# A change to a kernel

A Trainium2 kernel in Tile. Each change is traced through the code before it is run; then its result is given, and at the end why.

## The inputs

From the reference program:

~~~python
D_MODEL = 2048
BATCH = 1
SEQ = 256
DEPTH = 1
CTX_LEN = 256
GRID_W = 64
MLA_HEADS = 8
MLA_Q_RANK = 512
MLA_KV_RANK = 512
MLA_NOPE = 128
MLA_ROPE = 64
MLA_V = 128
MLA_QK = MLA_NOPE + MLA_ROPE
ROPE_BASE = 10000.0
Q_BLOCK = 128
DN_HEADS = 8
DN_DK = 128
DN_DV = 128
DN_CONV = 3
DN_CHUNK = 64
FFN_HIDDEN = 5504
FFN_CONV = 3
EPS = 1e-6
IN_SPLITS = (MLA_Q_RANK, MLA_KV_RANK, MLA_ROPE,
             DN_HEADS * DN_DK, DN_HEADS * DN_DK, DN_HEADS * DN_DV, DN_HEADS * DN_DV,
             2 * DN_HEADS, 2 * DN_HEADS, D_MODEL, D_MODEL)
IN_WIDTH = sum(IN_SPLITS)
kernel_name = 'hybrid_mla_gdn_convglu_dit'
_drawn_inputs = setup_inputs
def setup_inputs(seed: int = 0) -> dict:
    key = jax.random.key(seed)
    ks = jax.random.split(key, 32)
    L, D, H = DEPTH, D_MODEL, DN_HEADS
    f32 = jnp.float32
    def nrm(i, shape, scale):
        return jax.random.normal(ks[i], shape, f32) * scale
    def gain(i, n):
        return 1.0 + 0.01 * jax.random.normal(ks[i], (L, n), f32)
    dt = jnp.exp(jax.random.uniform(ks[20], (L, 2, H), f32, math.log(1e-3), math.log(1e-1)))
    dt_bias = dt + jnp.log(-jnp.expm1(-dt))
    a_log = jnp.log(jax.random.uniform(ks[21], (L, 2, H), f32, 1.0, 16.0))
    return {
        'x': nrm(0, (BATCH, SEQ, D), 1.0),
        'c': nrm(1, (BATCH, D), 1.0),
        'ctx': nrm(2, (BATCH, CTX_LEN, D), 1.0),
        'c_ctx': nrm(3, (D,), 1.0),
        'w_ada': nrm(4, (L, D, 6 * D), 0.5 * D ** -0.5),
        'b_ada': nrm(5, (L, 6 * D), 0.01),
        'norm_mix': gain(6, D),
        'w_in': nrm(7, (L, D, IN_WIDTH), D ** -0.5),
        'q_a_norm': gain(8, MLA_Q_RANK),
        'w_q_b': nrm(9, (L, MLA_Q_RANK, MLA_HEADS * MLA_QK), MLA_Q_RANK ** -0.5),
        'kv_a_norm': gain(10, MLA_KV_RANK),
        'w_kv_b': nrm(11, (L, MLA_KV_RANK, MLA_HEADS * (MLA_NOPE + MLA_V)), MLA_KV_RANK ** -0.5),
        'q_norm': gain(12, MLA_QK),
        'k_norm': gain(13, MLA_QK),
        'w_o_mla': nrm(14, (L, MLA_HEADS * MLA_V, D), (MLA_HEADS * MLA_V) ** -0.5),
        'dn_conv': nrm(15, (L, DN_CONV, DN_HEADS * (2 * DN_DK + DN_DV)), DN_CONV ** -0.5),
        'dn_a_log': a_log,
        'dn_dt_bias': dt_bias,
        'dn_o_norm': gain(16, DN_DV),
        'w_o_dn': nrm(17, (L, DN_HEADS * DN_DV, D), (DN_HEADS * DN_DV) ** -0.5),
        'w_out': nrm(18, (L, D, D), D ** -0.5),
        'norm_ffn': gain(19, D),
        'w_ffn_up': nrm(22, (L, D, 2 * FFN_HIDDEN), D ** -0.5),
        'ffn_conv': nrm(23, (L, FFN_CONV, FFN_HIDDEN), FFN_CONV ** -0.5),
        'w_ffn_down': nrm(24, (L, FFN_HIDDEN, D), FFN_HIDDEN ** -0.5),
    }
def setup_inputs(seed=0):
    import zlib
    import numpy as np
    out = dict(_drawn_inputs(seed))
    spreads = {}
    factors = {'ctx': 3.594,
     'b_ada': 5.844,
     'norm_mix': 8.0,
     'q_a_norm': 29.332,
     'w_q_b': 4.249,
     'kv_a_norm': 30.094,
     'q_norm': 24.539,
     'k_norm': 28.008,
     'dn_a_log': 2.811,
     'dn_o_norm': 33.951,
     'norm_ffn': 37.729}
    for name, (base, spread) in spreads.items():
        noise = np.random.default_rng([zlib.crc32(name.encode()), seed]).standard_normal(out[name].shape)
        drawn = base * np.exp(spread * noise) if base else spread * noise
        out[name] = jnp.asarray(drawn.astype(out[name].dtype))
    for name, factor in factors.items():
        out[name] = (out[name] * factor).astype(out[name].dtype)
    return out
~~~

## The kernel

This version passes the check below. Parts that the changes do not touch are left out, as marked.

~~~python
from contextlib import ExitStack
import concourse.bass as bass
import concourse.tile as tile
from concourse import mybir
from concourse.masks import make_identity
from concourse._compat import with_exitstack
F32 = mybir.dt.float32
F32R = mybir.dt.float32r
AF = mybir.ActivationFunctionType
ALU = mybir.AluOpType
AX = mybir.AxisListType
PSUM = bass.MemoryType.PSUM
DRAM = bass.MemoryType.DRAM
P = 128
D = 2048
KD = D // P
T = 256
HEADS = 8
FF = 5504
NFF = FF // P
EPS = 1e-6
NEG = -1.0e9
N1 = 3
G3 = 96 + 256 * N1
GR = 1024
GH = 512
NR = 5
NH = 6
AD = 0.55
GD0 = 2
SC = 7500
ON = 3000
CA = 3000
# ... lines 34 to 46 stand in the diff
SCALE = 192.0 ** -0.5
@with_exitstack
def hybrid_block(ctx: ExitStack, tc: tile.TileContext, io, dbg=None):
    nc = tc.nc
    act, dve, pool, sync = nc.scalar, nc.vector, nc.gpsimd, nc.sync
    class Ordered:
        def __init__(self, engine):
            self.engine, self.pinned = engine, False
        def __getattr__(self, name):
            f = getattr(self.engine, name)
            def issue(*a, **k):
                i = f(*a, **k)
                if self.pinned:
                    tc.keep_in_program_order(i)
# ... lines 61 to 67 stand in the diff
    ad = ctx.enter_context(pool_("ad", 1))
    hp = ctx.enter_context(pool_("hp", 1))
    wr = ctx.enter_context(pool_("wr", 2))
    psm = ctx.enter_context(tc.tile_pool(name="psm", bufs=4, space=PSUM))
    psa = ctx.enter_context(tc.tile_pool(name="psa", bufs=4, space=PSUM))
    dram = ctx.enter_context(tc.tile_pool(name="dram", bufs=1, space=DRAM))
    def dump(name, ap):
        if dbg is not None and name in dbg:
            sync.dma_start(dbg[name], ap)
    ident = const.tile([P, P], F32, name="ident")
    make_identity(nc, ident)
    ones = const.tile([P, 1], F32, name="ones")
    dve.memset(ones, 1.0)
    onesr = const.tile([P, P], F32R, name="onesr")
# ... lines 82 to 96 stand in the diff
        act.copy(hi, raw)
        dve.tensor_tensor(out=lo, in0=raw, in1=hi, op=ALU.subtract)
    def raw_w(src):
        n = src.shape[1]
        raw = wr.tile([P, GR], F32, tag="raw", name="raw", bufs=NR)[:, :n]
        sync.dma_start(raw, src)
        return raw
    def load_w(src):
        g = []
        for o in range(0, src.shape[1], GR):
            raw = raw_w(src[:, o : min(o + GR, src.shape[1])])
            for i in range(0, raw.shape[1], GH):
                n = min(GH, raw.shape[1] - i)
                hi = wp.tile([P, GH], F32R, tag="whi", name="whi", bufs=NH)[:, :n]
                lo = wp.tile([P, GH], F32R, tag="wlo", name="wlo", bufs=NH)[:, :n]
                split(raw[:, i : i + n], hi, lo)
                g.append((hi, lo))
        return lambda o, m=P: tuple(w[:, o % GH : o % GH + m] for w in g[o // GH])
    def lazy_w(src):
        cur = [None, None]
        def W(o, m=P):
            if cur[0] != o // GR:
                cur[:] = o // GR, load_w(src[:, o // GR * GR : min(o // GR * GR + GR, src.shape[1])])
            return cur[1](o % GR, m)
        return W
    def mm_hl(ps, M, w, x, first, last):
        hi, lo = w
        xf = x.rearrange("p a b -> p (a b)")
        if last and not first:
            pe.matmul(ps[:M, :T], lo, x[:, 0, :], start=False, stop=False)
            pe.matmul(ps[:M, :], hi, xf, start=False, stop=True)
        else:
            pe.matmul(ps[:M, :], hi, xf, start=first, stop=False)
            pe.matmul(ps[:M, :T], lo, x[:, 0, :], start=False, stop=last)
    def col_sum(out, x, w, start=True, stop=True):
        for j in range(4):
            js = slice(32 * j, 32 * j + 32)
            pe.matmul(out[js], x[:, js], w, start=start, stop=stop)
    def rsq(pl, out, in_, n):
        pool.tensor_tensor(out=out, in0=in_, in1=half.broadcast_to([P, n]), op=ALU.pow)
    def row_diag(pl, r, n):
        rh = pl.tile([P, n], F32R, tag="rb_h", name="rb_h")
        rl = pl.tile([P, n], F32, tag="rb_l", name="rb_l")
        dve.tensor_copy(rh, r)
        dve.tensor_tensor(out=rl, in0=r, in1=rh, op=ALU.subtract)
        idb = ident.unsqueeze(1).broadcast_to([P, n, P])
        dgs = []
        for v in (rh, rl):
            dg = pl.tile([P, n, P], F32R, tag="rb_d", name="rb_d", bufs=2)
            dve.tensor_tensor(out=dg, in0=idb, in1=v.unsqueeze(2).broadcast_to([P, n, P]), op=ALU.mult)
            dgs.append(dg)
        return dgs
    def row_spread(ps, dgs, n):
        for k, dg in enumerate(dgs):
            pe.matmul(ps[:, : n * P], onesr, dg.rearrange("p a b -> p (a b)"), start=k == 0, stop=k == 1)
    def row_bcast(pl, ps, r, n):
        row_spread(ps, row_diag(pl, r, n), n)
    class Rms:
        def __init__(self, pl, K, ns):
            self.pl, self.K, self.n, self.k = pl, K, 2 * ns, 0
            self.ss = psa.tile([P, 4], F32, tag="aux", name="ss")
        def add(self, *xs):
            sq = self.pl.tile([P, 2, T], F32, tag="sq", name="sq")
            for s, x in enumerate(xs):
                act.activation(sq[:, s], x, AF.Square)
            self.add_sq(sq)
        def add_sq(self, sq):
            sqf = sq.rearrange("p a b -> p (a b)")
            for t in range(self.n):
                col_sum(self.ss[:, t : t + 1], sqf[:, t * P : (t + 1) * P], ones[:, 0:1], self.k == 0 and t == 0, self.k == self.K - 1 and t == self.n - 1)
            self.k += 1
        def finish(self, mul, out):
            n, pl = self.n, self.pl
            ms = pl.tile([P, 4], F32, tag="ms", name="ms", bufs=1)[:, :n]
            dve.tensor_scalar(out=ms, in0=self.ss[:, :n], scalar1=mul, scalar2=EPS, op0=ALU.mult, op1=ALU.add)
            rsq(pl, ms, ms, n)
            bc_ps = psa.tile([P, 512], F32, tag="aux", name="bc_ps")
            for t in range(n):
                pe.matmul(bc_ps[:, t * P : t * P + P], ms[:, t : t + 1].broadcast_to([P, P]), ident, start=True, stop=True)
            if out is not None:
                act.copy(out.rearrange("p a b -> p (a b)"), bc_ps[:, : n * P])
            return bc_ps
    def rms_bcast(pl, K, src, mul, out):
        r = Rms(pl, K, len(src(0)))
        for k in range(K):
            r.add(*src(k))
        r.finish(mul, out)
    class Side:
        def __init__(self, gen):
            self.gen, self.owed = gen, 0
        def __call__(self, ns):
            self.owed += ns
            while self.gen is not None and self.owed > 0:
                cost = next(self.gen, None)
                if cost is None:
                    self.gen = None
                else:
                    self.owed -= cost
        def finish(self):
            self(1 << 60)
    adaT = const.tile([P, 64], F32, name="adaT")
    def ada_rest():
        def load(i):
            w = wr.tile([P, GR], F32, tag="raw", name="rawa", bufs=NR)
            c, n = divmod(i, 32)
            sync.dma_start(w, io["wada2"][c, (n // 16 + c) % 2, n % 16])
            return w
        parts = ad.tile([P, 2, 16], F32, name="parts")
        half, ahead = None, load(0)
        for i in range(128):
# ... lines 207 to 214 stand in the diff
            dve.tensor_tensor_reduce(out=w, in0=w, in1=sch, scale=1.0, scalar=0.0, op0=ALU.mult, op1=ALU.add, accum_out=parts[:, h, j : j + 1])
            if n == 31:
                cs = slice(16 * c, 16 * c + 16)
                dve.tensor_tensor(out=adaT[:, cs], in0=parts[:, 0], in1=parts[:, 1], op=ALU.add)
                dve.tensor_tensor(out=adaT[:, cs], in0=adaT[:, cs], in1=bada[:, 32 + 16 * c : 48 + 16 * c], op=ALU.add)
                ada.done = c + 1
# ... lines 221 to 227 stand in the diff
    pa = pA.enter_context(pool_("pa", 1))
    pA2 = ctx.enter_context(ExitStack())
    pa2 = pA2.enter_context(pool_("pa2", 2))
    scb = pa.tile([P, 2, D], F32, name="scb")
    shs = pa.tile([P, KD, 2], F32, name="shs")
# ... lines 233 to 239 stand in the diff
    sc = const.tile([P, KD, 2], F32, name="sc")
    dve.scalar_tensor_tensor(out=sc, in0=th, scalar=1.0, in1=cv, op0=ALU.add, op1=ALU.mult)
    dve.tensor_scalar(out=sc, in0=sc, scalar1=0.5, scalar2=None, op0=ALU.mult)
    dve.scalar_tensor_tensor(out=b1, in0=bada[:, 16:32], scalar=1.0, in1=nmix, op0=ALU.add, op1=ALU.mult)
    csf = pa.tile([P, KD, 32], F32, name="csf")
    pool.memset(csf, 0.0)
# ... lines 246 to 264 stand in the diff
        for m in range(4):
            for j in range(4):
                pe.matmul(amp[32 * j : 32 * j + 32, :T], csf[:, 4 * m + j], raws[m][:, j * T : j * T + T], start=m == 0, stop=m == 3)
        row = pa2.tile([P, T], F32, tag="row", name="row", bufs=1)
        oact.copy(row, amp[:, :T])
        return amp, row
    def mod_cols(p, scale, amp, row):
        for j in range(2):
            col_sum(amp[:, T + 2 * j : T + 2 * j + 2], row[:, j * P : (j + 1) * P], sel[:, :2])
        for j in range(2):
            k = slice(2 * p + j, 2 * p + j + 1)
            out, mul, add = (aas, nmix[:, k], b1[:, k]) if scale else (shs, 1.0, bada[:, k])
# ... lines 277 to 307 stand in the diff
        for s, xs in enumerate((xl, xc)):
            odve.scalar_tensor_tensor(out=H[s][:, k, 1], in0=xs[:, k], scalar=shs[:, k, s : s + 1], in1=H[s][:, k, 0], op0=ALU.add, op1=ALU.subtract)
    def first_mm(k, gh, gl, a, b):
        for j, (o, m) in list(enumerate(FW))[a:b]:
            hi, lo = gh[:, o : o + m], gl[:, o : o + m]
            for s in range(2):
                ps = first_ps[j][:m, s * T : s * T + T]
                pe.matmul(ps, hi, H[s][:, k, 0], start=k == 0 and s == 0, stop=False)
                pe.matmul(ps, hi, H[s][:, k, 1], start=False, stop=False)
# ... lines 317 to 415 stand in the diff
        dump(f"h{s}", H[s].bitcast(F32))
    def gather(ps, M, out, scale=None):
        act.copy(out, ps[:M, T:])
        dve.tensor_tensor(out=out, in0=ps[:M, :T], in1=out, op=ALU.add)
    pA2.close()
    krd = mid.tile([96, 2, T], F32, tag="krd", name="krd")
    pX = ctx.enter_context(ExitStack())
    dkx = pX.enter_context(pool_("px", 1, "right")).tile([P, 2 * N1, 2, T], F32, name="dkx")
    act.copy(krd.rearrange("p a b -> p (a b)"), first_ps[0][:96])
    for j in range(2 * N1):
        dst = dkx[:, j].rearrange("p a b -> p (a b)")
        if j % 2:
            act.copy(dst, first_ps[1 + j])
        else:
            dve.tensor_copy(dst, first_ps[1 + j])
    pA.close()
    wp = ctx.enter_context(pool_("wp", 2))
    pB = ctx.enter_context(ExitStack())
    pb = pB.enter_context(pool_("pb", 1))
    def proj(src, segs, side=lambda c: None):
        W = load_w(src)
        pss = [psm.tile([P, 512], F32, tag="mm", name="mmp") for _ in segs]
        for k in range(KD):
            for ps, s in zip(pss, segs):
                mm_hl(ps, P, W(k * P), H[s][:, k], k == 0, k == KD - 1)
            side(353 * len(segs))
        return pss
    gd = mid.tile([P, 8, 16], F32, name="gd")
    EG = pb.tile([P, 4, 2, 8, 64], F32, name="EG")
    pG = ctx.enter_context(ExitStack())
    pg = pG.enter_context(pool_("pg", 1))
    pg2 = pG.enter_context(pool_("pg2", 2))
    g2 = pg.tile([96, 8, 2, 64], F32, name="g2")
    for s in range(2):
        kv = krd[64:96, s]
        act.copy(g2[64:96, 4 * s : 4 * s + 4, 0], kv.rearrange("p (s i) -> p s i", i=64))
        act.copy(g2[64:96, 4 * s : 4 * s + 4, 1], kv[:, ::-1].rearrange("p (s i) -> p s i", i=64))
    gps = psa.tile([P, 8, 32], F32, tag="aux", name="gps")
    for st in range(8):
        pe.transpose(gps[:, st], g2[64:96, st].rearrange("p a b -> p (a b)"), ident[64:96, 64:96])
    for d in range(2):
        dve.tensor_copy(gd[64 * d : 64 * d + 64], gps[64 * d : 64 * d + 64, :, 16 * d : 16 * d + 16])
    xg = pg.tile([P, 8, 8], F32, name="xg")
    dve.tensor_tensor(out=xg, in0=gd[:, :, 0:8], in1=off["dt_bias"].unsqueeze(1).broadcast_to([P, 8, 8]), op=ALU.add)
    ax = pg.tile([P, 8, 8], F32, name="ax")
    dve.scalar_tensor_tensor(out=ax, in0=xg, scalar=-1.0, in1=xg, op0=ALU.mult, op1=ALU.max)
    u = pg.tile([P, 8, 8], F32, name="ux")
    act.activation(u, ax, AF.Exp, scale=-1.0)
    u2 = pg.tile([P, 8, 8], F32, name="u2x")
    dve.tensor_scalar(out=u2, in0=u, scalar1=2.0, scalar2=None, op0=ALU.add)
    dve.reciprocal(out=u2, in_=u2)
    z = pg.tile([P, 8, 8], F32, name="zx")
    dve.tensor_tensor(out=z, in0=u, in1=u2, op=ALU.mult)
    w2 = pg.tile([P, 8, 8], F32, name="w2x")
    dve.tensor_tensor(out=w2, in0=z, in1=z, op=ALU.mult)
    pl = pg.tile([P, 8, 8], F32, name="plx")
    dve.tensor_scalar(out=pl, in0=w2, scalar1=1.0 / 15, scalar2=None, op0=ALU.mult)
    for n in (13, 11, 9, 7, 5, 3):
        dve.scalar_tensor_tensor(out=pl, in0=pl, scalar=1.0 / n, in1=w2, op0=ALU.add, op1=ALU.mult)
    dve.scalar_tensor_tensor(out=pl, in0=pl, scalar=1.0, in1=z, op0=ALU.add, op1=ALU.mult)
    dve.tensor_scalar(out=xg, in0=xg, scalar1=0.0, scalar2=None, op0=ALU.max)
    dve.scalar_tensor_tensor(out=xg, in0=pl, scalar=2.0, in1=xg, op0=ALU.mult, op1=ALU.add)
    ea = pg.tile([P, 8], F32, name="ea")
    act.activation(ea, off["a_log"], AF.Exp)
    g = pg.tile([P, 8, 8], F32, name="gx")
    dve.scalar_tensor_tensor(out=g, in0=xg, scalar=-1.0, in1=ea.unsqueeze(1).broadcast_to([P, 8, 8]), op0=ALU.mult, op1=ALU.mult)
# ... lines 482 to 485 left out
    msk = vectors(pg, "masks", MASKS)
# ... lines 487 to 500 left out
    split(g, ghl[:, 0], ghl[:, 1])
# ... lines 502 to 504 left out
    dve.tensor_copy(identr, ident)
    mnegr = pg.tile([P, 8, 64], F32R, name="mnegr")
    dve.tensor_copy(mnegr, m_neg.unsqueeze(1).broadcast_to([P, 8, 64]))
    E = hp.tile([P, 8, 8, 64], F32, tag="x16", name="E")
    mle64 = msk["m_le64"]
    for st in range(8):
        B = [pg2.tile([P, 8, 64], F32R, tag=f"B{n}", name="B") for n in range(2)]
        for n in range(2):
            dve.tensor_tensor(out=B[n], in0=mle64.unsqueeze(1).broadcast_to([P, 8, 64]),
                              in1=ghl[:, n, st].unsqueeze(2).broadcast_to([P, 8, 64]), op=ALU.mult)
# ... lines 515 to 519 left out
        dve.tensor_tensor(out=E[:, st], in0=E[:, st], in1=beta[:, st].unsqueeze(2).broadcast_to([P, 8, 64]), op=ALU.mult)
# ... lines 521 to 543 left out
    dve.tensor_scalar(out=conv, in0=off["dn_conv"].rearrange("p (f w) -> p f w", w=3), scalar1=0.5, scalar2=None, op0=ALU.mult)
# ... lines 545 to 552 left out
    def dn_silu(x, f, ns, tag):
        y, t = dn_conv(x, f, ns)
        dve.scalar_tensor_tensor(out=y, in0=t, scalar=1.0, in1=y, op0=ALU.add, op1=ALU.mult)
        sq = pb.tile([P, ns, T], F32, tag=tag, name="sqk")
        act.activation(sq, y, AF.Square)
        return y, sq
    def dn_norm(sq, ns, post):
        n = 2 * ns
        sp = psa.tile([P, 4], F32, tag="aux", name="sp")
        sqf = sq.rearrange("p a b -> p (a b)")
        for c in range(n):
            col_sum(sp[:, c : c + 1], sqf[:, c * P : (c + 1) * P], ones[:, 0:1])
# ... lines 565 to 568 left out
    def dn_scale(y, dgs, ns, dst):
        bp = psa.tile([P, 512], F32, tag="aux", name="bp")
        row_spread(bp, dgs, 2 * ns)
        for s in range(ns):
            dve.tensor_tensor(out=dst[:, 4 * s : 4 * s + 4, 0], in0=bp[:, s * T : (s + 1) * T].rearrange("p (s i) -> p s i", i=64),
                              in1=y[:, s].rearrange("p (s i) -> p s i", i=64), op=ALU.mult)
        reverse(dst, ns)
    def reverse(dst, ns):
        for s in range(ns):
            v = dst[:, 4 * s : 4 * s + 4]
            act.copy(v[:, :, 1], v[:, ::-1, 0, ::-1])
    def dn_head(h, kx, vx, qx):
# ... lines 581 to 587 left out
        yield 6000
        dgs = dn_norm(ksq, 2, 1.0)
        turn(h, VT, "v", Vs)
        yield 3800
# ... lines 592 to 595 left out
        yield 3800
# ... lines 597 to 611 left out
        yield 3400
# ... lines 613 to 621 left out
    def turn(h, src, which, scr):
        o = pb2.tile([P, 8, P], F32, tag="KE", name="KE")
        for q in range(2):
            tp = psa.tile([P, 4, P], F32, tag="aux", name="tp")
            for j in range(4):
                pe.transpose(tp[:, j], src[:, 4 * q + j].rearrange("p d i -> p (d i)"), ident)
            if which == "k":
                dve.tensor_tensor(out=o[:, 4 * q : 4 * q + 4], in0=tp,
                                  in1=kb[:, 4 * q : 4 * q + 4, h].unsqueeze(2).broadcast_to([P, 4, P]), op=ALU.mult)
            else:
                act.copy(o[:, 4 * q : 4 * q + 4], tp)
        (sync if which == "k" else act).dma_start(scr[:, :, h].rearrange("s p c -> p s c"), o)
    def head_inputs(h, side=lambda c: None):
        if h < N1:
            xs = [dkx[:, 2 * h], dkx[:, 2 * h + 1]]
        else:
            xs = []
            for w in ("wdk", "wdv"):
                pss = proj(io[w][h], (0, 1), side)
                x = pb2.tile([P, 2, T], F32, tag="cx", name="cx")
                for s in range(2):
                    gather(pss[s], P, x[:, s])
                xs.append(x)
        ps = proj(io["wdq"][h], (0,), side)[0]
# ... lines 646 to 651 left out
    def chains(*hs):
        for h in hs:
            yield from dn_head(h, *ins.pop(h))
    qax = dkx[:, 0:2].rearrange("p f s t -> p (f s) t")
    pe.pinned = True
    for heads, nxt in (((3, 0), (4, 1)), ((4, 1), (5, 2)), ((5, 2), (6,)), ((6,), (7,)), ((7,), ())):
        main = sum(5650 if h < N1 else 28200 for h in nxt) or 22600
# ... lines 659 to 664 left out
        if not nxt:
            for f in range(4):
                gather(proj(io["wqa"][f], (0,), side)[0], P, qax[:, f])
        work.finish()
    pe.pinned = False
# ... lines 670 to 672 left out
    def inverse():
# ... lines 674 to 680 left out
        yield 0
        for j in range(1, 31):
            m = 31 - j
            t = tmp[:, : 2 * j * m].rearrange("p (b c i) -> p b c i", b=2, i=m)
            dve.tensor_tensor(out=t, in0=X[:, :, 0:j, j].unsqueeze(3).broadcast_to([P, 2, j, m]),
                              in1=X[:, :, j, j + 1 :].unsqueeze(2).broadcast_to([P, 2, j, m]), op=ALU.mult)
            dve.tensor_tensor(out=X[:, :, 0:j, j + 1 :], in0=X[:, :, 0:j, j + 1 :], in1=t, op=ALU.add)
            yield 150 + 4.2 * j * m
        dve.memset(flat.rearrange("p (b x) -> p b x", b=2)[:, :, 0:1024:33], 1.0)
        xt = pi.tile([P, 32, 32], F32, name="xt")
        act.copy(xt, X[:, 0].rearrange("p c j -> p j c"))
        for g in range(4):
            gs = slice(32 * g, 32 * g + 32)
            for n, x in enumerate((xt, X[:, 0], X[:, 1])):
                sync.dma_start(Xq[n, :, g], x[gs])
        yield 1000
        pI.close()
    def off_diagonal():
# ... lines 699 to 703 left out
        def load(q):
            rs = slice(4 * q, 4 * q + 4)
            uo = pi.tile([P, 4, 32], F32, tag="uo", name="uo", bufs=2)
            sync.dma_start(uo, Uo[:, :, rs].rearrange("g j r i -> (g j) r i"))
            xd = pi.tile([P, 2, 4, 32], F32, tag="xd", name="xd", bufs=2)
            for n in range(2):
                sync.dma_start(xd[:, n], Xq[2 * n, rs].rearrange("r g j c -> (g j) r c"))
            return uo, xd
        ahead = load(0)
        yield OD
        for q in range(8):
            uo, xd = ahead
            if q < 7:
                ahead = load(q + 1)
            for n in range(2):
                src = uo if n == 0 else ip
                for g in range(4):
                    gs = slice(32 * g, 32 * g + 32)
                    act.copy(bd[n][gs, :, gs], src[gs])
# ... lines 723 to 725 left out
                if n == 0:
                    yield OC
            act.copy(uo, ip)
            act.dma_start(Xo[4 * q : 4 * q + 4].rearrange("r g c i -> (g c) r i"), uo)
            yield OC
# ... lines 731 to 743 left out
    def gate_tiles(jobs):
        for w, f, out, fin in jobs:
            W = lazy_w(io[w][f])
            ps = psm.tile([P, 512], F32, tag="mm", name="gtp")
            for k in range(KD):
                mm_hl(ps, P, W(k * P), H[0][:, k], k == 0, k == KD - 1)
                if k % 4 == 3 and k < KD - 1:
                    yield 1300
            gate_fin(ps, out, fin)
            yield 1300
    onh = mid.tile([P, 1], F32, name="onh")
    dve.tensor_scalar(out=onh, in0=off["o_norm"], scalar1=0.5, scalar2=None, op0=ALU.mult)
# ... lines 756 to 763 left out
    kvn = hp.tile([P, 4, 2, 2, T], F32R, tag="x16", name="kvn")
    qan_ = pc.tile([P, 4, 2, T], F32R, name="qan_")
    krt = pc.tile([P, 2, 512], F32R, name="krt")
    rope = vectors(pc, "rope", ROPE)
# ... lines 768 to 774 left out
    for k in range(4):
        dve.scalar_tensor_tensor(out=qax[:, k], in0=qax[:, k], scalar=qan[:, k : k + 1], in1=bq[:, 0], op0=ALU.mult, op1=ALU.mult)
        split(qax[:, k], qan_[:, k, 0], qan_[:, k, 1])
    cosT, sinT, perm = rope["cos"], rope["sin"], rope["perm"]
    qkn = pc.tile([P, 1], F32, name="qkn")
    dve.tensor_tensor(out=qkn, in0=off["qn_n"], in1=off["kn_n"], op=ALU.mult)
    krs = pn.tile([64, 2, T], F32, name="krs")
    act.activation(krs, krd[0:64], AF.Square)
    krp = psa.tile([P, 4], F32, tag="aux", name="krp")
    for t in range(4):
        col_sum(krp[:, t : t + 1], krs.rearrange("p a b -> p (a b)")[:, t * P : (t + 1) * P], ones[0:64, 0:1])
# ... lines 786 to 788 left out
    dve.tensor_scalar(out=krf[0:64], in0=krd[0:64], scalar1=off["kn_r"][0:64], scalar2=None, op0=ALU.mult)
    rp = psa.tile([64, T], F32, tag="aux", name="rp")
    pe.matmul(rp, perm[0:64, 0:64], krf[0:64, 0], start=True, stop=True)
    dve.tensor_scalar(out=perm, in0=perm, scalar1=off["qn_r"], scalar2=None, op0=ALU.mult)
# ... lines 793 to 797 left out
    split(krf.rearrange("p a b -> p (a b)"), krt[:, 0], krt[:, 1])
    kvx = pn.tile([P, 4, 2, T], F32, name="kvx")
    for f in range(4):
        pss = proj(io["wkva"][f], (0, 1))
        for s in range(2):
            gather(pss[s], P, kvx[:, f, s])
# ... lines 804 to 808 left out
    for k in range(4):
        dve.scalar_tensor_tensor(out=kvx[:, k], in0=kvx[:, k], scalar=kvan[:, k : k + 1], in1=bk, op0=ALU.mult, op1=ALU.mult)
        split(kvx[:, k], kvn[:, k, 0], kvn[:, k, 1])
# ... lines 812 to 821 left out
    def diag(r):
# ... lines 823 to 826 left out
        idb = ident.unsqueeze(1).broadcast_to([P, 4, P])
        dg = []
        for v in (rh, rl):
            d = pc2.tile([P, 4, P], F32R, tag="rb_d", name="rb_d")
            dve.tensor_tensor(out=d, in0=idb, in1=v.unsqueeze(2).broadcast_to([P, 4, P]), op=ALU.mult)
            dg.append(d)
        return dg
    def mla_project(b):
        W = lazy_w(io["wkvb"][b])
        kts, bks, sqs, dgs = [], [], [], []
        lat = [kvn[:, k].rearrange("p n a b -> p n (a b)") for k in range(4)]
        def k_head(h2):
# ... lines 839 to 842 left out
            act.activation(ksq, kps, AF.Square)
            kt = pc2.tile([P, 2, 512], F32R, tag=f"kt{h2}", name="kt")
            split(kps, kt[:, 0], kt[:, 1])
            kts.append(kt)
            sqs.append(ksq)
        def k_norm(h2):
            ks = psa.tile([P, 4], F32, tag="aux", name="ks")
            for t in range(4):
                col_sum(ks[:, t : t + 1], sqs[h2][:, t * P : (t + 1) * P], ones[:, 0:1])
            km = pc2.tile([P, 4], F32, tag="km", name="km")
            dve.scalar_tensor_tensor(out=km, in0=ks, scalar=1.0 / 192, in1=krm, op0=ALU.mult, op1=ALU.add)
            rsq(pc, km, km, 4)
            return km
        def k_scale(km, h2):
            dg = diag(km)
            yield 500
            bp = psa.tile([P, 512], F32, tag="aux", name="kbp")
            for n in range(2):
                pe.matmul(bp, onesr, dg[n].rearrange("p a b -> p (a b)"), start=n == 0, stop=n == 1)
            kbc = pc2.tile([P, 512], F32, tag=f"kbc{h2}", name="kbc", bufs=1)
            act.copy(kbc, bp)
            bks.append(kbc)
        def v_tile(t):
# ... lines 866 to 868 left out
            split(vps, V[:, t, 0], V[:, t, 1])
        def q_tile(j):
# ... lines 871 to 878 left out
            act.activation(qsq[:, j], qx, AF.Square)
            return qx
        k_head(0)
        yield 2600
        k_head(1)
        yield 2600
# ... lines 885 to 889 left out
        yield 3500
# ... lines 891 to 895 left out
        yield 2600
        W = lazy_w(io["wqb"][b])
        qts = [pc2.tile([P, 2, T], F32R, tag=f"qt{j}", name="qt") for j in range(3)]
        qsq = pc2.tile([P, 3, T], F32, tag="qsq", name="qsq", bufs=1)
        for _ in sc0:
# ... lines 901 to 903 left out
        for _ in sc1:
            pass
        yield 3500
        qx = q_tile(2)
        yield 1300
# ... lines 909 to 912 left out
        dve.scalar_tensor_tensor(out=qx, in0=qx, scalar=off["qn_r"], in1=cosT, op0=ALU.mult, op1=ALU.mult)
        dve.tensor_tensor(out=qx, in0=qx, in1=rq, op=ALU.add)
        for h2 in range(2):
            hs, ls = slice(64 * h2, 64 * h2 + 64), slice(64 - 64 * h2, 128 - 64 * h2)
            act.copy(qts[2][hs, h2], qx[hs])
            dve.tensor_tensor(out=qts[2][ls, h2], in0=qx[hs], in1=qts[2][hs, h2], op=ALU.subtract)
        qs = psa.tile([P, 2, 2], F32, tag="aux", name="qs")
        for t in range(2):
            for j in range(3):
                col_sum(qs[:, t], qsq[:, j, t * P : (t + 1) * P], off["pick"][:, 2 * j : 2 * j + 2], j == 0, j == 2)
# ... lines 923 to 927 left out
        yield 1700
    def mla_attend(b):
        kts, bks, V, qts, qm = pairs.pop(b)
# ... lines 931 to 949 left out
        def turn(h2, t):
            tp = psa.tile([P, 4, P], F32, tag="aux", name="ptp")
            for j in range(4):
                pe.transpose(tp[:, j], sx[h2, t][:, j * P : (j + 1) * P], ident)
            ts_ = slice(t * P, (t + 1) * P)
            split(tp, PTs[h2][:, :, 0, ts_], PTs[h2][:, :, 1, ts_])
# ... lines 956 to 964 left out
        yield 1300
        scores(0, 1)
        yield 1300
        turn(0, 0)
        scores(1, 0)
        yield 1800
        turn(0, 1)
        scores(1, 1)
        yield 1800
        turn(1, 0)
        values(0)
        yield 1800
        turn(1, 1)
        yield 500
        values(1)
        yield 1300
# ... lines 981 to 988 left out
    for b in range(4):
# ... lines 990 to 995 left out
        for _ in at:
# ... lines 997 to 1000 left out
    for _ in range(4 * GD0):
# ... lines 1002 to 1008 left out
    YM = hp.tile([P, HEADS, 2, T], F32R, tag="x16", name="YM")
    yraw = pd.tile([P, HEADS, T], F32, tag="o", name="yraw")
    sync.dma_start(yraw, Ys)
    split(yraw, YM[:, :, 0], YM[:, :, 1])
    dump("YM", YM.bitcast(F32))
    dump("zo", Zs)
    def branch(w, wh, f, ymat, out):
# ... lines 1016 to 1019 left out
        W = load_w(io[w][f])
        ps = psm.tile([P, 512], F32, tag="mm", name="brp")
        for k in range(HEADS):
            mm_hl(ps, P, W(k * P), ymat[:, k], k == 0, k == HEADS - 1)
            if k == 3:
                yield 1300
# ... lines 1026 to 1029 left out
        yield 1300
    gts = {}
    o = pd.tile([P, HEADS, T], F32, tag="o", name="o")
    def scan():
# ... lines 1034 to 1067 left out
        yield 0
        for n, st in enumerate(steps):
# ... lines 1070 to 1091 left out
            yield CA
            y = ps1.tile([P, HEADS, P], F32, tag="y", name="y")
            for q in range(2):
# ... lines 1095 to 1098 left out
                act.copy(y[:, h4], yp)
            if not last:
                tt = load_system(n + 1)
            yield CB
            if lat:
                op = [psm.tile([P, 4, 2, 64], F32, tag="mm", name="op") for q in range(2)]
            for q in range(2):
# ... lines 1106 to 1112 left out
                if not last:
                    for d in range(2):
# ... lines 1115 to 1118 left out
                        if first:
                            act.copy(S[:, h4, d], sp)
# ... lines 1121 to 1125 left out
            if lat:
                for d in range(2):
                    c = st if d == 0 else 3 - st
                    for q in range(2):
                        dst = o[:, 4 * q : 4 * q + 4, 64 * c : 64 * c + 64]
                        src = op[q][:, :, d] if d == 0 else op[q][:, :, d, ::-1]
                        if st < 2:
                            act.copy(dst, src)
                        else:
                            dve.tensor_tensor(out=dst, in0=src, in1=dst, op=ALU.add)
            yield CC
        pS.close()
    def o_norm():
# ... lines 1139 to 1141 left out
        for h in range(HEADS):
            sq = po.tile([P, T], F32, tag="osq", name="osq", bufs=2)
            act.activation(sq, o[:, h], AF.Square)
            for t in range(2):
                col_sum(osp[:, 2 * h + t : 2 * h + t + 1], sq[:, t * P : (t + 1) * P], ones[:, 0:1])
# ... lines 1147 to 1151 left out
        yield ON
        for q in range(4):
            bp = psa.tile([P, 512], F32, tag="aux", name="obp")
            row_bcast(po, bp, om[:, 4 * q : 4 * q + 4], 4)
            for h in (2 * q, 2 * q + 1):
                dve.tensor_tensor(out=o[:, h], in0=bp[:, (h % 2) * T : (h % 2) * T + T], in1=o[:, h], op=ALU.mult)
                split(o[:, h], YD[:, h, 0], YD[:, h, 1])
            yield ON
    def e_fill():
        for f in range(KD):
            for n in range(4):
                c = next(gates, None)
                if c is not None:
                    yield c
            yield from branch("womla", 0, f, YM, t1[:, f])
    fill = Side(e_fill())
    for c in scan():
        fill(RE * c)
        ada(ADS * c)
# ... lines 1171 to 1179 left out
    MA = hp.tile([P, 8, 2, T], F32R, tag="x16", name="MA")
    MB = pM.enter_context(pool_("pm", 1, "right")).tile([P, 8, 2, T], F32R, name="MB")
    MG = [m[:, k] for m in (MA, MB) for k in range(8)]
    for f in range(KD):
        t2 = pd3.tile([P, T], F32, tag="t2", name="t2")
        for _ in branch("wodn", 1, f, YD, t2):
            pass
        dve.tensor_tensor(out=t2, in0=t2, in1=t1[:, f], op=ALU.add)
        split(t2, MG[f][:, 0], MG[f][:, 1])
# ... lines 1189 to 1192 left out
    for f in range(KD):
        W = load_w(io["wout"][f])
        ps = psm.tile([P, 512], F32, tag="mm", name="ops")
        for k in range(KD):
            mm_hl(ps, P, W(k * P), MG[k], k == 0, k == KD - 1)
        if f % 2 == 0:
            xr = pd3.tile([P, 2, T], F32, tag="xr", name="xr")
            sync.dma_start(xr, io["xT"][:, f : f + 2])
# ... lines 1201 to 1203 left out
        sq = pd3.tile([P, T], F32, tag="t2", name="x1q")
        act.activation(sq if f else ssq[:, 0], x1[:, f], AF.Square)
        if 0 < f < KD - 1:
            dve.tensor_tensor(out=ssq[:, 0], in0=ssq[:, 0], in1=sq, op=ALU.add)
        ada(WO)
# ... lines 1209 to 1212 left out
    for v in (ssq, sq.unsqueeze(1)):
        rms.add_sq(v)
    ms = pd3.tile([P, 2], F32, tag="ms", name="ms", bufs=1)
    dve.tensor_scalar(out=ms, in0=rms.ss[:, :2], scalar1=1.0 / D, scalar2=EPS, op0=ALU.mult, op1=ALU.add)
    rsq(pd3, ms, ms, 2)
    b2 = psa.tile([P, T], F32, tag="aux", name="b2")
    for n in range(2):
        pe.matmul(b2[:, n * P : n * P + P], ms[:, n : n + 1].broadcast_to([P, P]), ident, start=True, stop=True)
    a2 = pd.tile([P, KD], F32, name="a2")
    dve.scalar_tensor_tensor(out=a2, in0=adaT[:, 32:48], scalar=1.0, in1=nffn, op0=ALU.add, op1=ALU.mult)
    H2 = hp.tile([P, KD, 2, T], F32R, tag="h", name="H2")
# ... lines 1224 to 1230 left out
    fps = {j: psm.tile([P, 512], F32, tag="mm", name="fps") for j in ffn[:4]}
    for kq in range(4):
        Ws = [load_w(io[w][f][:, kq * 512 : kq * 512 + 512]) for w, f in ffn[:4]]
# ... lines 1234 to 1243 left out
    GA = hp.tile([P, 8, 2, T], F32R, tag="x16", name="GA")
    GB = pf.tile([P, NFF - 8, 2, T], F32R, name="GB")
    glu = lambda f: GA[:, f] if f < 8 else GB[:, f - 8]
    fcv = off["ffn_conv"].rearrange("p (f w) -> p f w", w=3)
    dve.tensor_scalar(out=fcv, in0=fcv, scalar1=0.5, scalar2=None, op0=ALU.mult)
    for f in range(NFF):
        xs = []
        for w in ("wgate", "wval"):
            ps = fps.get((w, f))
            if ps is None:
                W = load_w(io[w][f])
                ps = psm.tile([P, 512], F32, tag="mm", name="fps")
# ... lines 1256 to 1268 left out
        split(y, glu(f)[:, 0], glu(f)[:, 1])
        ada(1000)
    ada.finish()
    for f in range(KD):
        ps = psm.tile([P, 512], F32, tag="mm", name="dps")
        W = load_w(io["wdown"][f])
# ... lines 1275 to 1279 left out
        sync.dma_start(io["out"][f], yx)
# ... lines 1281 to 1283 left out
VECS = [("norm_mix", 16), ("norm_ffn", 16), ("q_a_norm", 4), ("kv_a_norm", 4), ("b_ada", 96), ("dt_bias", 8), ("a_log", 8),
        ("dn_conv", 72),         ("qn_n", 1), ("kn_n", 1), ("qn_r", 1), ("kn_r", 1), ("pick", 6), ("o_norm", 1), ("ffn_conv", 3 * NFF)]
def host(i):
# ... lines 1287 to 1293 left out
    a["xT"] = np.ascontiguousarray(i["x"][0].T.reshape(KD, P, T).transpose(1, 0, 2))
    a["ctxT"] = np.ascontiguousarray(i["ctx"][0].T.reshape(KD, P, T).transpose(1, 0, 2))
    a["cv"] = np.ascontiguousarray(np.stack([col(i["c"][0]), col(i["c_ctx"])], axis=2))
    wa = i["w_ada"][0]
    q = np.arange(P)[:, None]
    a["sel"] = np.ascontiguousarray(np.concatenate([q % 32 == np.arange(2)[None], q % 32 == 0], 1).astype(np.float32))
    a["wadab"] = np.ascontiguousarray(wa[:, :D].reshape(4, 4, P, 8, T).transpose(3, 0, 2, 1, 4)).reshape(8, 4, P, 1024)
    a["wadas"] = np.ascontiguousarray(wa[:, D : 2 * D].T).reshape(KD, P, D).copy()
    nat = wa[:, D : 2 * D].reshape(2, 2, 4, P, 8, T).transpose(4, 0, 3, 1, 2, 5).reshape(8, 2, P, D)
    for p in SCP:
        a["wadas"][2 * p : 2 * p + 2] = nat[p]
    wi = i["w_in"][0]
    kr = np.concatenate([wi[:, 1024:1088], wi[:, 5184:5192], wi[:, 5200:5208], wi[:, 5192:5200], wi[:, 5208:5216]], 1)
    kv = [wi[:, o + P * h : o + P * h + P] for h in range(N1) for o in (2112, 3136)]
    a["wfirst"] = np.ascontiguousarray(np.concatenate([kr, *kv], 1)).reshape(KD, P, G3)
# ... lines 1309 to 1326 left out
    w2 = wa[:, 2 * D :].reshape(2, 1024, 4, 16, P)
# ... lines 1328 to 1356 left out
    for n, l in (("vecs", VECS), ("masks", MASKS), ("rope", ROPE)):
        a[n] = np.ascontiguousarray(np.concatenate([v[m] for m, _ in l], 1))
    return a
def kernel(**inputs):
# ... lines 1361 to 1365 left out
    io = {n[3:]: nc.dram_tensor(n, v.shape, mybir.dt.from_np(v.dtype), kind="ExternalInput").ap() for n, v in arrays.items()}
    io["out"] = nc.dram_tensor("out_0", (KD, P, T), F32, kind="ExternalOutput").ap()
    with tile.TileContext(nc) as tc:
        hybrid_block(tc, io)
    r = run_bass_kernel_spmd(nc, [arrays], core_ids=[0])
    return np.ascontiguousarray(r.results[0]["out_0"].reshape(D, T).T)[None]
~~~

## The check

Each version is built for the chip and then run in the instruction-level simulator with its race detector on. The run must end, and the outputs must be finite and agree with the reference within bounds. A version can fail by a data race, a semaphore race, a deadlock, NaN or inf, wrong values, a read of memory that it has not written, or a refusal by the build. The simulator fills memory that was never written with NaN and refuses most reads of bytes that still belong to an earlier tile. Tile gives a tile its slot at its first write; tiles of one tag take their slots in the order in which the code first writes them, while other ready work may be reordered; a deadlock over slots is found when the kernel is built.

## Change 1, to the kernel above

~~~diff
--- before.py
+++ after.py
@@ -34,13 +34,13 @@
 CB = 2000
 CC = 7000
 RE = 1.0
-ADS = 0.4
+ADS = 0.3
 OD = 8000
 OC = 4000
-WO = 500
+WO = 2000
 IK = 7000
-NW = 3
-SCP = (2, 5, 7)
+NW = 4
+SCP = (0, 2, 4, 6)
 R0 = 1.3
 R1 = 1.0
 ADB = 4000
@@ -61,7 +61,8 @@
                 return i
             return issue
     pe, oact, odve = (Ordered(e) for e in (nc.tensor, nc.scalar, nc.vector))
-    oact.pinned = odve.pinned = True
+    osync = Ordered(nc.sync)
+    oact.pinned = odve.pinned = osync.pinned = True
     def pool_(name, bufs, side="left"):
         return tc.tile_pool(name=name, bufs=bufs, side=side, reuse_waits="tile")
     const = ctx.enter_context(pool_("const", 1))
@@ -82,15 +83,15 @@
     dve.tensor_copy(onesr, ones.broadcast_to([P, P]))
     half = const.tile([P, 1], F32, name="half")
     dve.memset(half, -0.5)
-    def vectors(pl, name, names):
+    def vectors(pl, name, names, queue=sync):
         t = pl.tile([P, io[name].shape[1]], F32, name=name)
-        sync.dma_start(t, io[name])
+        queue.dma_start(t, io[name])
         pos, d = 0, {}
         for nm, n in names:
             d[nm] = t[:, pos : pos + n]
             pos += n
         return d
-    off = vectors(const, "vecs", VECS)
+    off = vectors(const, "vecs", VECS, act)
     nmix, nffn, qan, kvan = off["norm_mix"], off["norm_ffn"], off["q_a_norm"], off["kv_a_norm"]
     bada = off["b_ada"]
     def split(raw, hi, lo):
@@ -207,8 +208,12 @@
             c, n = divmod(i, 32)
             h, j = (n // 16 + c) % 2, n % 16
             if h != half:
+                for _ in range(2 if i else 0):
+                    yield 1300
                 half, sch = h, ad.tile([P, GR], F32, tag="sch", name="sch")
                 sync.dma_start(sch, Sc[h])
+                for _ in range(4):
+                    yield 1300
             w = ahead
             if i < 127:
                 ahead = load(i + 1)
@@ -221,7 +226,6 @@
             yield 1300
     pH = ctx.enter_context(ExitStack())
     ph = pH.enter_context(pool_("ph", 1, "right"))
-    H = [pl.tile([P, KD, 2, T], F32R, tag="h", name=f"h{s}") for s, pl in enumerate((hp, ph))]
     xl = hp.tile([P, KD, T], F32, tag="x16", name="xl")
     mid = ctx.enter_context(pool_("mid", 1))
     pA = ctx.enter_context(ExitStack())
@@ -233,7 +237,7 @@
     aas = pa.tile([P, KD, 2], F32, name="aas")
     b1 = pa.tile([P, KD], F32, name="b1")
     cv = pa.tile([P, KD, 2], F32, name="cv")
-    sync.dma_start(cv, io["cv"])
+    act.dma_start(cv, io["cv"])
     xc = pa.tile([P, KD, T], F32, name="xc")
     th = pa.tile([P, KD, 2], F32, name="cth")
     act.activation(th, cv, AF.Tanh, scale=0.5)
@@ -246,19 +250,18 @@
     for s in range(2):
         dve.tensor_copy(csf[:, :, s], sc[:, :, s])
     sel = pa.tile([P, 3], F32, name="sel")
-    sync.dma_start(sel, io["sel"])
-    def spread(s):
-        for q in range(4):
-            bp = psm.tile([P, 4, P], F32, tag="mm", name="scp")
-            for j in range(4):
-                pe.matmul(bp[:, j], sc[:, 4 * q + j, s : s + 1].broadcast_to([P, P]), ident, start=True, stop=True)
-            (oact.copy if s else odve.tensor_copy)(scb[:, s, q * 512 : q * 512 + 512], bp.rearrange("p a b -> p (a b)"))
+    act.dma_start(sel, io["sel"])
+    def spread(s, q):
+        bp = psm.tile([P, 4, P], F32, tag="mm", name="scp")
+        for j in range(4):
+            pe.matmul(bp[:, j], sc[:, 4 * q + j, s : s + 1].broadcast_to([P, P]), ident, start=True, stop=True)
+        (oact.copy if s else odve.tensor_copy)(scb[:, s, q * 512 : q * 512 + 512], bp.rearrange("p a b -> p (a b)"))
     Sc = dram.tile([2, P, GR], F32, name="Sc")
     def load_shift(p):
         raws = []
         for m in range(4):
             raws.append(wr.tile([P, GR], F32, tag="raw", name="raw", bufs=NR))
-            sync.dma_start(raws[m], io["wadab"][p, m])
+            osync.dma_start(raws[m], io["wadab"][p, m])
         return raws
     def mod_mm(raws):
         amp = psa.tile([P, T + 4], F32, tag="aux", name="amp")
@@ -277,31 +280,31 @@
             oact.activation(out[:, 2 * p + j], amp[:, T + 2 * j : T + 2 * j + 2], AF.Identity, bias=add, scale=mul)
     def load_scale(k):
         w = pa2.tile([P, D], F32, tag="wt", name="wt", bufs=NW)
-        sync.dma_start(w, io["wadas"][k])
+        osync.dma_start(w, io["wadas"][k])
         return w
     scm = {}
     def scale_dot(k, s):
-        junk = wts[k]
         if s == 0:
             scm[k] = pa2.tile([P, 2], F32, tag="scm", name="scm")
-            junk = pa2.tile([P, D], mybir.dt.bfloat16, tag="sq", name="junk")
+        junk = ad.tile([P, D], mybir.dt.bfloat16, tag="sch", name="junk")
         odve.tensor_tensor_reduce(out=junk, in0=wts[k], in1=scb[:, s], scale=1.0, scalar=0.0, op0=ALU.mult, op1=ALU.add, accum_out=scm[k][:, s : s + 1])
     def scale_fin(k):
         oact.activation(aas[:, k], scm.pop(k), AF.Identity, bias=b1[:, k : k + 1], scale=nmix[:, k : k + 1])
     def load_first(k):
         gr = pa2.tile([P, G3], F32, tag="gr", name="gr", bufs=3)
-        sync.dma_start(gr, io["wfirst"][k])
+        osync.dma_start(gr, io["wfirst"][k])
         return gr
     def first_hi(k):
         g = [pa2.tile([P, G3], F32R, tag=n, name=n) for n in ("gh", "gl")]
         oact.copy(g[0], grs[k])
         return g
     def h_prep(k, gh, gl):
-        if k:
+        late = k and k % 2 == 0 and k // 2 in SCP
+        if late:
             odve.tensor_tensor(out=gl, in0=grs.pop(k), in1=gh, op=ALU.subtract)
         for s, xs in enumerate((xl, xc)):
             odve.scalar_tensor_tensor(out=xs[:, k], in0=xs[:, k], scalar=aas[:, k, s : s + 1], in1=(bc if k else bcp)[:, s], op0=ALU.mult, op1=ALU.mult)
-        if k == 0:
+        if not late:
             odve.tensor_tensor(out=gl, in0=grs.pop(k), in1=gh, op=ALU.subtract)
         for s, xs in enumerate((xl, xc)):
             oact.activation(H[s][:, k, 0], xs[:, k], AF.Identity, bias=shs[:, k, s : s + 1], scale=1.0)
@@ -317,99 +320,95 @@
                 pe.matmul(ps, lo, H[s][:, k, 0], start=False, stop=k == KD - 1 and s == 1)
     FW = [(0, 96)] + [(96 + P * j, P) for j in range(2 * N1)]
     bc = pa.tile([P, 2, T], F32, name="bc")
-    wts = {0: load_scale(0)}
+    wts, shifts, grs = {}, {}, {}
+    def load(*what):
+        for kind, n in what:
+            d, f = {"w": (wts, load_scale), "s": (shifts, load_shift), "g": (grs, load_first)}[kind]
+            d[n] = f(n)
+    load(("w", 0))
     for q in range(4):
         ks = slice(4 * q, 4 * q + 4)
-        sync.dma_start(xl[:, ks], io["xT"][:, ks])
-        sync.dma_start(xc[:, ks], io["ctxT"][:, ks])
-    shift = load_shift(0)
-    grs = {}
-    for k in range(3):
-        grs[k] = load_first(k)
-        if k < 2:
-            wts[k + 1] = load_scale(k + 1)
+        osync.dma_start(xl[:, ks], io["xT"][:, ks])
+        osync.dma_start(xc[:, ks], io["ctxT"][:, ks])
+    load(("w", 1), ("s", 0), ("g", 0), ("g", 1), ("w", 2))
     pe.pinned = True
     pss = psa.tile([P, 512], F32, tag="aux", name="pss")
-    sqs = {}
-    def square(k, s, e):
-        if k not in sqs:
-            sqs[k] = pa2.tile([P, 2, 2, T], F32, tag="sq", name="sq")
-        x = (xl, xc)[s][:, k : k + 2]
+    Sq = ph.tile([P, KD, 2, T], F32, tag="h", name="sq")
+    def square(s, e, a, b):
+        x = (xl, xc)[s][:, a:b]
         if e is oact:
-            e.activation(sqs[k][:, :, s], x, AF.Square)
+            e.activation(Sq[:, a:b, s], x, AF.Square)
         else:
-            e.tensor_tensor(out=sqs[k][:, :, s], in0=x, in1=x, op=ALU.mult)
-    def square_sum(k):
-        sq = sqs.pop(k)
-        for j in range(2):
-            g = (k + j) % 4
-            pe.matmul(pss[32 * g : 32 * g + 32], ones.broadcast_to([P, 32]), sq[:, j].rearrange("p a b -> p (a b)"), start=k + j < 4, stop=k + j >= KD - 4)
-    spread(0)
-    for s in range(2):
-        for k in (0, 2):
-            square(k, s, oact)
-    spread(1)
-    for k in (0, 2):
-        square_sum(k)
-    scale_dot(0, 0)
-    for k in range(4, KD, 2):
-        square(k, 0, oact)
-        square(k, 1, oact if k in (6, 8) else odve)
-        square_sum(k)
-        if k == 4:
-            scale_dot(0, 1)
-    part = pa2.tile([P, 512], F32, tag="sq", name="part")
-    oact.copy(part, pss)
+            e.tensor_tensor(out=Sq[:, a:b, s], in0=x, in1=x, op=ALU.mult)
+    def square_sum(q):
+        for j in range(4):
+            pe.matmul(pss[32 * j : 32 * j + 32], ones.broadcast_to([P, 32]), Sq[:, 4 * q + j].rearrange("p a b -> p (a b)"), start=q == 0, stop=q == 3)
+    def scale_mm(p):
+        return mod_mm([wts[2 * p + m // 2][:, m % 2 * GR : m % 2 * GR + GR] for m in range(4)])
+    for q in range(4):
+        spread(0, q)
+    square(0, oact, 0, 4)
+    square(1, odve, 0, 4)
+    for q in range(2):
+        spread(1, q)
+    for q in range(1, 3):
+        square(0, oact, 4 * q, 4 * q + 4)
+        square(1, odve, 4 * q, 4 * q + 4)
+        square_sum(q - 1)
+        spread(1, q + 1)
+    square(0, oact, 12, 16)
+    square(1, odve, 12, 14)
+    square(1, oact, 14, 16)
+    for q in range(2, 4):
+        square_sum(q)
+    bcf = bc.rearrange("p a b -> p (a b)")
+    oact.copy(bcf, pss)
     msp = psa.tile([P, 4], F32, tag="aux", name="msp")
     for n in range(4):
-        col_sum(msp[:, n : n + 1], part[:, n * P : n * P + P], sel[:, 2:3])
+        col_sum(msp[:, n : n + 1], bcf[:, n * P : n * P + P], sel[:, 2:3])
     ms = pa2.tile([P, 4], F32, tag="ms", name="ms", bufs=1)
     odve.tensor_scalar(out=ms, in0=msp, scalar1=1.0 / D, scalar2=EPS, op0=ALU.mult, op1=ALU.add)
     rsq(pa2, ms, ms, 4)
-    scale_fin(0)
-    later = mod_mm(shift)
+    later = scale_mm(0)
     bc_ps = psa.tile([P, 512], F32, tag="aux", name="bc_ps")
     for n in range(4):
         pe.matmul(bc_ps[:, n * P : n * P + P], ms[:, n : n + 1].broadcast_to([P, P]), ident, start=True, stop=True)
     bcp = bc_ps.rearrange("p (a b) -> p a b", a=2)
+    mod_cols(0, True, *later)
+    later = mod_mm(shifts[0])
+    mod_cols(0, False, *later)
+    H = [hp.tile([P, KD, 2, T], F32R, tag="h", name="h0"), ph.tile([P, KD, 2, T], F32R, tag="h", name="h1")]
     hk = first_hi(0)
-    mod_cols(0, False, *later)
     h_prep(0, *hk)
     oact.copy(bc, bcp)
-    shift = load_shift(1)
-    wts[3] = load_scale(3)
-    grs[3] = load_first(3)
+    load(("s", 1), ("w", 3), ("g", 2), ("g", 3))
     first_ps = [(psm if j < 4 else psa).tile([P, 512], F32, tag="mm" if j < 4 else "aux", name="fp") for j in range(2 * N1 + 1)]
-    dots = {1: [1, 1], 2: [2, 2], 3: [3, 3], 5: [6, 6], 6: [7], 7: [7, 8], 8: [8, 9], 9: [9], 11: [12, 12], 12: [13], 13: [13]}
+    dots = {0: (2, 2), 1: (3, 3), 3: (6,), 4: (6, 7), 5: (7,), 7: (10,), 8: (10, 11), 9: (11,), 11: (14,), 12: (14, 15), 13: (15,)}
+    loads = {
+        0: "w4 w5 g4", 1: "s2 w6 g5", 2: "w7 g6 s3", 3: "g7 w8 w9", 4: "s4 w10 g8", 5: "w11 g9", 6: "g10 s5",
+        7: "g11 w12 w13", 8: "s6 w14 g12", 9: "w15 g13", 10: "g14 s7", 11: "g15",
+    }
     for k in range(KD):
-        p, later = (k + 2) // 2, None
-        if k > 1 and p < KD // 2:
-            if k % 2 == 0:
-                later = p, False, *mod_mm(shift)
-            elif p in SCP:
-                later = p, True, *mod_mm([wts[2 * p + m // 2][:, m % 2 * GR : m % 2 * GR + GR] for m in range(4)])
+        later = None
         nxt = first_hi(k + 1) if k + 1 < KD else None
-        first_mm(k, *hk, 0, 3)
-        if k == 1:
-            later = 1, False, *mod_mm(shift)
-            first_mm(k, *hk, 3, 5)
+        first_mm(k, *hk, 0, 2)
+        p = (k + 2) // 2
+        if k == 1 or k % 2 == 0 and 0 < k < KD - 2:
+            later = p, False, *mod_mm(shifts.pop(p))
+        elif k % 2 and k + 1 < KD and (k + 1) // 2 in SCP:
+            later = (k + 1) // 2, True, *scale_mm((k + 1) // 2)
+        first_mm(k, *hk, 2, 4)
         if later:
             mod_cols(*later)
-        first_mm(k, *hk, 5 if k == 1 else 3, 2 * N1 + 1)
-        for c in dots.get(k + 1, ()):
-            scale_dot(c, int(c in scm))
-        if k == 1:
-            shift = load_shift(2)
-        if k > 1 and k % 2 == 0 and k + 4 < KD:
-            shift = load_shift(k // 2 + 2)
+        first_mm(k, *hk, 4, 2 * N1 + 1)
         if k + 1 < KD:
             if k + 1 in scm:
                 scale_fin(k + 1)
             h_prep(k + 1, *(hk := nxt))
-        if k + 4 < KD:
-            wts[k + 4] = load_scale(k + 4)
-            grs[k + 4] = load_first(k + 4)
-        if k == 12:
+        for c in dots.get(k, ()):
+            scale_dot(c, int(c in scm))
+        load(*((w[0], int(w[1:])) for w in loads.get(k, "").split()))
+        if k == 13:
             tc.keep_in_program_order(act.dma_start(Sc.rearrange("h p i -> p h i"), scb[:, 0].rearrange("p (h i) -> p h i", h=2)))
     pe.pinned = False
     for s in range(2):
~~~

### Trace

**Step 1, the hunks in order.**
- Constants: `ADS`, `WO`, `NW = 4` (slots of tag `wt`), `SCP = (0, 2, 4, 6)`.
- `osync`: a pinned wrapper on the sync queue.
- `vectors` takes a queue, and `off` loads through `act`.
- `ada_rest`: extra yields around the `sch` load.
- `H` is created later; `cv` and `sel` load through `act`; `spread` takes `q`.
- Loads of `raw` in `load_shift`, and of `wt` and `gr`, go through `osync`.
- `scale_dot`: junk is always bf16, in `ad`, tag `sch`.
- `h_prep`: the `gl` subtraction moves for most k.
- Start-up: `Sq` in `ph` tag `h`, `bc` as a temporary, `scale_mm(0)`, `H` allocated after it.
- Main loop: new `dots` and `loads` tables, mod order, `Sc` store at k = 13.

**Step 2, space.** `pa2` gains one `wt` slot, 2048 * 4 = 8192 B. Tag `sq` disappears: its largest tile was 2*2*256*4 = 4096 B, two slots, 8192 B. The net is zero. `Sq` is 16*2*256*4 = 32768 B, exactly `h1`'s size. `junk` is 2048*2 = 4096 B, equal to `sch` at 1024*4.

**Step 3, `wt` slots against the pinned sync queue.** Does a load wait for a reader that stands later in the code? Tiles 0-3 fill four slots. w4 and w5 (k=0) need w0 and w1, read by `scale_mm(0)` before the loop. w6 (k=1) needs w2, whose dots (2, 2) are at k=0. w7 (k=2) needs w3, dots at k=1. w8 and w9 (k=3) need w4 and w5, read by `scale_mm(2)` in the same trip, before the loads. w10 (k=4) needs w6, dots at k=3 and k=4, again before the load. w11 (k=5) needs w7, second dot at k=5. w12 and w13 (k=7) follow `scale_mm(4)`. w14 (k=8) follows the second dot of 10, and w15 (k=9) that of 11. Every wait points backward in the code.

**Step 4, `gr` and `raw`.** `gr` has three slots. g3 needs g0, whose last reader is `grs.pop(0)` in `h_prep(0)`, before that load. In the loop g(k+4) needs g(k+1), popped in `h_prep(k+1)` earlier in the same trip; g15 at k=11 needs g12. `raw` has five slots, and each shift takes four. s1 follows `mod_mm(shifts[0])`; s2 at k=1 follows `shifts.pop(1)`; s3 at k=2 follows `pop(2)`; s4, s5, s6 and s7 at k=4, 6, 8 and 10 follow pops 3, 4, 5 and 6. `pop(7)` occurs at k=12, which is below 14. No cycle.

**Step 5, is each modulation column written before use?** Scale columns 0,1 come from `mod_cols(0, True, ...)`; 4,5, 8,9 and 12,13 from p = 2, 4, 6 at k = 3, 7, 11, before `h_prep(4)`, `h_prep(8)` and `h_prep(12)` in those trips. Columns 2, 3, 6, 7, 10, 11, 14, 15 need both dots before `scale_fin`. 2: dots at k=0, fin at k=1. 7: k=4 and 5, fin at k=6. 14: k=11 and 12, fin at k=13. 15: k=12 and 13, fin at k=14. Shift pair 1 is written at k=1 before `h_prep(2)`; pair 7 at k=12, before `h_prep(14)` at k=13. All sixteen columns of both are covered. `scm` has two slots: 6 reuses 2's after its fin at k=1, and 15 reuses 11's after its fin at k=10.

**Step 6, layout for `scale_mm`.** The host's `nat` gives slab 2p+a, with column b*1024 + c*256 + t holding row 1024a + 512b + 128c. `wts[2 * p + m // 2][:, m % 2 * GR ...]` has a = m//2 and b = m%2, so slice j is row block 4m + j, matching `csf[:, 4 * m + j]`. The host loops over the same `SCP`, so the pair 0 slabs are converted too.

**Step 7, sum of squares.** Stream 0 covers blocks 0-4, 4-8, 8-12, 12-16; stream 1 the same, the last as 12-14 and 14-16. Each `square_sum(q)` follows its squares. Quadrant j accumulates blocks 4q+j, with start only at q=0. On trn2 `first_mm` clears bits per bank and quadrant, as the Trainium skill's PSUM page states, so the four groups in `pss` do not disturb one another. `sel[:, 2:3]` takes one row per quadrant, giving the full sum. `bc` holds that copy until `oact.copy(bc, bcp)`, which comes after the `col_sum` reads and before `h_prep(1)`, the first reader of the real `bc`.

**Step 8, reuse of `Sq` by `h1`.** `H` is bound before `h_prep(0)` runs, and the closures look it up at call time. `h1`'s first write is in `h_prep(0)`; `Sq`'s last reader is `square_sum(3)`, which the `ms` chain already precedes. The slot wait looks backward.

**Step 9, PSUM slots.** `aux` order: `pss`, `msp`, scale `amp`, `bc_ps`, shift `amp`, then three `fp` tiles. The shift `amp` takes `pss`'s slot after the copy to `bcf`. The `fp` tiles take the slots of `msp`, the scale `amp` and the shift `amp`, all read by then. One slot remains for a single `amp` per trip; trip 0 makes none, and each `mod_cols` closes its `amp` in the same trip. `mm` has four slots, cycled by eight `spread` tiles, then held by four `fp`. Can `mod_cols` restarting the bank lose `amp[:, :T]`? `oact.copy(row, ...)` has read it, and Tile orders the two engines in one bank.

**Step 10, `scale_dot`.** The in-place write into `wts[k]` is gone, and the second dot still reads intact weights. Output is bf16 with an fp32 `accum_out`, the form s == 0 already had, and both tensor inputs are full-partition SBUF. Consecutive junks share one slot, all written by the vector engine in order. `sch` is first written by `ada_rest`, whose printed calls come after `pA.close()`.

**Step 11, `h_prep` order and queues.** `gl` and `xs` are independent, so either order gives the same values; `gl` is written before `first_mm(k)`. `off`, `cv` and `sel` on `act` are ordinary tile DMAs with tracked readers. `Sc` is stored at k = 13, after `scb` is complete; Tile tracks the later load.

**Step 12, `ada_rest` pace.** `h` changes at i = 0, 16, 48, 80, 112. The yields add 5*4 + 4*2 = 28 steps of 1300, and `ADS` drops. Could `adaT[:, 32:48]` be read before it is written? The lines around the readers (1189-1192, 1209-1212) are left out. `ada.done = c + 1` records progress per block, but its reader is not visible, so this stays open. During a yield `ahead` holds one of five `raw` slots; `raw_w` users split at once and free theirs, so four remain in rotation.

**Step 13, weighing.** No printed line gives a failure. The riskiest new access is `h1` over `Sq`, closed by `square_sum(3)` preceding `h_prep(0)`; next is `w8`/`w9` over `w4`/`w5`, closed by `scale_mm(2)` standing before the load. The remaining doubt is the unseen guard on `adaT`. The forecast is that the version passes.

Verdict before the run: it passes the check (chance of passing: 86 in 100).

### Result

The version passed the check. It also gave the right result on a Trainium2 chip.

## Why change 1 passed

A near version read memory that it had not written, or went out of bounds:

~~~text
RuntimeError: Attempt to read data for sbuf tensor shs_103 (id: 14) accessed memory that's uninitialized
~~~

From that version to this one:

~~~diff
--- before.py
+++ after.py
@@ -395,5 +395,5 @@
         p = (k + 2) // 2
         if k == 1 or k % 2 == 0 and 0 < k < KD - 2:
-            later = p - k % 2, False, *mod_mm(shifts.pop(p - k % 2))
+            later = p, False, *mod_mm(shifts.pop(p))
         elif k % 2 and k + 1 < KD and (k + 1) // 2 in SCP:
             later = (k + 1) // 2, True, *scale_mm((k + 1) // 2)
~~~

The version holds because each pair of `shs` columns is written before `h_prep` reads it. Pair 0 is written before the loop. Inside it, `p = (k + 2) // 2` gives pair 1 at k=1 and pairs 2, 3, 4, 5, 6, 7 at k = 2, 4, 6, 8, 10, 12. Each trip passes that same `p` to `shifts.pop(p)` and to `mod_cols`. The tightest case is pair 1: `mod_cols(*later)` in trip k=1 stands before `h_prep(k + 1, ...)`, which reads `shs[:, 2, s:s+1]` as the activation bias.

The near version used `p - k % 2`. For even k that changes nothing. At k=1 it gives 0: `shifts.pop(0)` succeeds, because `shifts[0]` was read earlier by index and not popped, and pair 0 is computed a second time. Columns 2 and 3 of `shs` then have no writer. The message names `shs_103` as uninitialized. It names no reader; the activation in `h_prep(2)` is the likely one, being the first use of column 2.

The deciding rule comes from the code and the message: a bias column must be written before it is read, and the simulator refuses such a read of unwritten SBUF. The version itself passed in the simulator and gave the right result on a chip.

The trace in hindsight. The forecast was right. Step 5 decided it, with "Shift pair 1 is written at k=1 before `h_prep(2)`", supported by the pop sequence in step 4; the intermediate pairs follow from those pops.

Step 8 is false in one clause: "`square_sum(3)`, which the `ms` chain already precedes". `square_sum(3)` comes first, then `oact.copy(bcf, pss)`, `msp` and `ms`. Its conclusion still stands, since step 13 has the order right.

The recounts of `wt`, `gr`, `raw`, `scm` and PSUM slots, and of the 28 yields, agree with the code. Step 12 left open whether `adaT` is ready in time, because the guarding lines are left out; the pass settles that for this version.

To carry over. When a software-pipelined loop's index arithmetic or special first trip is rewritten, list for every trip which columns are produced and which the next preparation step reads. A dictionary pop that succeeds does not show that the right entry was taken.
